# A change to a kernel

A Trainium2 kernel in Tile. Each change is traced through the code before it is run; then its result is given, and at the end why.

## The inputs

From the reference program:

~~~python
D_MODEL = 1024
BATCH = 1
SEQ = 1024
DEPTH = 2
D_INNER = 2 * D_MODEL
D_MLSTM = D_INNER // 2
D_RET = D_INNER - D_MLSTM
N_HEADS_MLSTM = 4
N_HEADS_RET = 4
HD_M = D_MLSTM // N_HEADS_MLSTM
HD_R = D_RET // N_HEADS_RET
CONV_K = 4
CHUNK = 64
EPS = 1e-6
ROPE_BASE = 10000.0
D_IN_PROJ = 5 * D_MLSTM + 2 * N_HEADS_MLSTM + 4 * D_RET
kernel_name = 'hybrid_mlstm_retention_parallel_heads'
_drawn_inputs = setup_inputs
def setup_inputs(seed: int = 0) -> dict:
    key = jax.random.key(seed)
    ks = jax.random.split(key, 16)
    f32 = jnp.float32
    x = jax.random.normal(ks[0], (BATCH, SEQ, D_MODEL), f32)
    c = jax.random.normal(ks[1], (BATCH, D_MODEL), f32)
    offset = jax.random.randint(ks[2], (BATCH, 1), 0, 4096, dtype=jnp.int32)
    positions = offset + jnp.arange(SEQ, dtype=jnp.int32)[None, :]
    w_ada = jax.random.normal(ks[3], (DEPTH, D_MODEL, 3 * D_MODEL), f32) * (0.5 * D_MODEL ** -0.5)
    b_ada = jax.random.normal(ks[4], (DEPTH, 3 * D_MODEL), f32) * 0.02
    norm_g = 1.0 + 0.02 * jax.random.normal(ks[5], (DEPTH, D_MODEL), f32)
    w_in = jax.random.normal(ks[6], (DEPTH, D_MODEL, D_IN_PROJ), f32) * (D_MODEL ** -0.5)
    conv_w = jax.random.normal(ks[7], (DEPTH, CONV_K, 2 * D_MLSTM), f32) * (CONV_K ** -0.5)
    conv_b = jax.random.normal(ks[8], (DEPTH, 2 * D_MLSTM), f32) * 0.02
    b_igate = jax.random.normal(ks[9], (DEPTH, N_HEADS_MLSTM), f32) * 0.1
    b_fgate = (jnp.linspace(3.0, 6.0, N_HEADS_MLSTM, dtype=f32)[None, :]
               + 0.1 * jax.random.normal(ks[10], (DEPTH, N_HEADS_MLSTM), f32))
    gn_m = 1.0 + 0.02 * jax.random.normal(ks[11], (DEPTH, D_MLSTM), f32)
    gn_r = 1.0 + 0.02 * jax.random.normal(ks[12], (DEPTH, D_RET), f32)
    w_out = jax.random.normal(ks[13], (DEPTH, D_INNER, D_MODEL), f32) * (D_INNER ** -0.5)
    final_g = 1.0 + 0.02 * jax.random.normal(ks[14], (D_MODEL,), f32)
    return {'x': x, 'c': c, 'positions': positions, 'w_ada': w_ada, 'b_ada': b_ada,
            'norm_g': norm_g, 'w_in': w_in, 'conv_w': conv_w, 'conv_b': conv_b,
            'b_igate': b_igate, 'b_fgate': b_fgate, 'gn_m': gn_m, 'gn_r': gn_r,
            'w_out': w_out, 'final_g': final_g}
def setup_inputs(seed=0):
    import zlib
    import numpy as np
    out = dict(_drawn_inputs(seed))
    spreads = {}
    factors = {'norm_g': 6.316,
     'conv_b': 64.0,
     'b_igate': 200.0,
     'gn_m': 22.254,
     'gn_r': 8.0,
     'final_g': 24.489}
    for name, (base, spread) in spreads.items():
        noise = np.random.default_rng([zlib.crc32(name.encode()), seed]).standard_normal(out[name].shape)
        drawn = base * np.exp(spread * noise) if base else spread * noise
        out[name] = __import__('jax').numpy.asarray(drawn.astype(out[name].dtype))
    for name, factor in factors.items():
        out[name] = (out[name] * factor).astype(out[name].dtype)
    return out
~~~

## The kernel

This version passes the check below. Parts that the changes do not touch are left out, as marked.

~~~python
import math
from contextlib import ExitStack
import numpy as np
import concourse.bass as bass
import concourse.tile as tile
from concourse import mybir
from concourse.masks import make_identity
from concourse._compat import with_exitstack
F32 = mybir.dt.float32
F32R = mybir.dt.float32r
I32 = mybir.dt.int32
AF = mybir.ActivationFunctionType
ALU = mybir.AluOpType
PSUM = bass.MemoryType.PSUM
DRAM = bass.MemoryType.DRAM
P = 128
D = 1024
T = 1024
DEPTH = 2
HD = 256
NH = 4
KT = D // P
HALF = 512
CH = 256
NCH = T // CH
EPS = 1e-6
OFF_MQ, OFF_MK, OFF_MV, OFF_MO, OFF_MZ, OFF_I = 0, 1024, 2048, 3072, 4096, 5120
OFF_RQ, OFF_RK, OFF_RV, OFF_RZ = 5128, 6152, 7176, 8200
MAG_Q = 1.5 * 2.0 ** 17
MAG_I = 1.5 * 2.0 ** 23
BIG = 1e30
NB = 59
NACC = 12
NW = 5
NR = 12
WHOLE = (0, 3)
def place(t):
    return t % 2 if t // 2 in WHOLE else 0
def span(j):
    return CH if j in WHOLE else P
GAMMA = [1.0 - 2.0 ** (-5.0 - h) for h in range(NH)]
C_FREQ = 0
C_GS = 1
C_EPS = 9
C_KS = 17
N_CONST = 29
def shape_constants():
    c = np.zeros((P, N_CONST), np.float32)
    step = np.arange(128, dtype=np.float32) * (np.float32(1.0) / np.float32(127.0))
    c[:, C_FREQ] = np.float32(1.0) / (10000.0 ** step.astype(np.float64)).astype(np.float32)
    p = np.arange(P, dtype=np.float64)
    for h in range(NH):
        for tt in range(2):
            c[:, C_GS + 2 * h + tt] = GAMMA[h] ** (-(p + 128 * tt))
            c[:, C_EPS + 2 * h + tt] = EPS * 256.0 * GAMMA[h] ** (-2.0 * (p + 128 * tt))
            c[:, C_KS + 3 * h + tt] = GAMMA[h] ** (CH - p - 128 * tt)
        c[:, C_KS + 3 * h + 2] = GAMMA[h] ** (P - p)
    return c
def two_pi_split():
    c = 1.0 / (2.0 * math.pi)
    def top(v):
        m, e = math.frexp(v)
        return math.ldexp(round(m * 4096.0) / 4096.0, e)
    c1 = top(c)
    c2 = top(c - c1)
    return c1, c2, float(np.float32(c - c1 - c2))
@with_exitstack
def tile_hybrid_trunk(ctx, tc, x, xt, c, positions, w_ada, b_ada, norm_g, w_in, w_blk, w_val, conv_w, conv_b,
                      b_igate, b_fgate, gn_m, gn_r, w_out, final_g, consts, out):
    nc = tc.nc
    V, A, G, PE, Q = nc.vector, nc.scalar, nc.gpsimd, nc.tensor, nc.sync
    x = x[0]
    out = out[0]
    cst = ctx.enter_context(tc.tile_pool(name="cst", bufs=1))
    big = ctx.enter_context(tc.tile_pool(name="big", bufs=NB))
    wrk = ctx.enter_context(tc.tile_pool(name="wrk", bufs=2))
    dpool = ctx.enter_context(tc.tile_pool(name="dram", bufs=1, space=DRAM))
    pp = ctx.enter_context(tc.tile_pool(name="pp", bufs=4, space=PSUM))
    pa = ctx.enter_context(tc.tile_pool(name="pa", bufs=4, space=PSUM))
    uid = [0]
    def nm(s):
        uid[0] += 1
        return f"{s}_{uid[0]}"
    def bt(dt=F32, n=512):
        return big.tile([P, n], dt, tag="b", name=nm("b"))
    def wt(tag, n, bufs, dt=F32):
        t = wrk.tile([P, 516 if tag == "acc" else n], dt, tag=tag, bufs=bufs, name=nm(tag))
        return t[:, 0:n] if tag == "acc" else t
    def ps_a():
        return pa.tile([P, 512], F32, tag="a", name=nm("pa"))
    def ps_x():
        return pp.tile([P, 512], F32, tag="x", bufs=2, name=nm("px"))
    def ps_z():
        return pp.tile([P, 512], F32, tag="z", bufs=2, name=nm("pz"))
    turn = [0]
    def ps_p():
        turn[0] ^= 1
        return ps_x() if turn[0] else ps_z()
    def f(ap):
        return ap.bitcast(F32)
    planned = [False]
    def late(ins):
        if planned[0]:
            tc.keep_in_program_order(ins)
        return ins
    class Later:
        def __getattr__(self, name):
            call = getattr(nc.vector, name)
            return lambda *a, **k: late(call(*a, **k))
    clock = [0]
    pending = []
    def launch(gen, delay=0, last=0):
        uid[0] += 1
        pending.append([clock[0] + delay, uid[0] + last * 1000000, gen])
    def tick():
        clock[0] += 1
        while True:
            due = [p for p in pending if p[0] <= clock[0]]
            if not due:
                return
            p = min(due, key=lambda q: (q[0], q[1]))
            try:
                p[0] = clock[0] + next(p[2])
            except StopIteration:
                pending.remove(p)
    def begin(gen):
        launch(gen, next(gen), 1)
    def drain():
        while pending:
            tick()
    def run_units(gen):
        for _ in gen:
            tick()
    def mm3(o, lt, rt, start, stop, more=False):
        PE.matmul(o, lt[0], rt[0], start=start, stop=False, skip_group_check=more)
        PE.matmul(o, lt[0], rt[1], start=False, stop=False, skip_group_check=more)
        PE.matmul(o, lt[1], rt[0], start=False, stop=stop, skip_group_check=more)
    ident = cst.tile([P, P], F32, tag="ident", name="ident")
    make_identity(nc, ident)
    ones = cst.tile([P, 1], F32, tag="ones", name="ones")
    V.memset(ones, 1.0)
    mhalf = cst.tile([P, 4], F32, tag="mhalf", name="mhalf")
    V.memset(mhalf, -0.5)
    rmask = cst.tile([P, 384], F32, tag="rmask", name="rmask")
    V.memset(rmask, 1.0)
    ones_r = cst.tile([P, P], F32R, tag="ones_r", name="ones_r")
# ... lines 147 to 149 left out
    kc = cst.tile([P, N_CONST], F32, tag="kc", name="kc")
    Q.dma_start(kc, consts)
    xdr = [dpool.tile([D, HALF], F32, name=f"xdr{i}") for i in range(2)]
    ndr = [[[dpool.tile([8, 32, HALF], F32, name=f"ndr{l}_{h}_{i}") for i in range(2)] for h in range(8)]
           for l in range(DEPTH)]
    gdr = [[[[dpool.tile([P, HALF], F32, name=f"gdr{l}_{h}_{m}_{i}") for i in range(2)] for m in range(2)]
            for h in range(8)] for l in range(DEPTH)]
    kdr = [[[dpool.tile([HD, HALF], F32, name=f"kdr{l}_{h}_{i}") for i in range(2)] for h in range(8)]
           for l in range(DEPTH)]
    qdr, kfr = ([[[dpool.tile([HD, HALF], F32, name=f"{n}{l}_{h}_{i}") for i in range(2)] for h in range(8)]
                 for l in range(DEPTH)] for n in ("qdr", "kfr"))
    vdr = [[[dpool.tile([2 * CH, HD], F32, name=f"vdr{l}_{h}_{j}") for j in range(NCH)] for h in range(8)]
           for l in range(DEPTH)]
    gbd = [dpool.tile([P, HALF], F32, name=f"gbd{i}") for i in range(2)]
    mdr = [dpool.tile([NH, T], F32, name=f"mdr{l}") for l in range(DEPTH)]
    ring = [cst.tile([P, 4 * 258], F32R, tag=f"ring{i}", name=f"ring{i}") for i in range(2)]
# ... lines 166 to 168 left out
    gsh = [cst.tile([P, 2, KT], F32, tag=f"gsh{l}", name=f"gsh{l}") for l in range(DEPTH)]
    def load_ada_rows(l):
        rows = wt("rows", P, 2)
        Q.dma_start(rows[0:8, :], norm_g[l].rearrange("(r c) -> r c", c=P))
        Q.dma_start(rows[8:32, :], b_ada[l].rearrange("(r c) -> r c", c=P))
        return rows
    def load_head_rows(l):
        rows = wt("rows", P, 2)
        Q.dma_start(rows[0:16, :], conv_b[l].rearrange("(r c) -> r c", c=P))
        Q.dma_start(rows[16:80, :], conv_w[l].rearrange("t (r c) -> (t r) c", c=P))
        Q.dma_start(rows[80:88, :], gn_m[l].rearrange("(r c) -> r c", c=P))
        Q.dma_start(rows[88:96, :], gn_r[l].rearrange("(r c) -> r c", c=P))
        bg = cst.tile([P, 1], F32, tag=f"bg{l}", name=f"bg{l}")
        Q.dma_start(bg[0:4, :], b_fgate[l].unsqueeze(1))
        Q.dma_start(bg[32:36, :], b_igate[l].unsqueeze(1))
        return rows, bg
    def ada_cols(l, rows):
        cl = cst.tile([P, P], F32, tag=f"cols{l}", name=f"cols{l}")
        bg = None
        pt = ps_a()
        PE.transpose(pt[:, 0:32], rows[0:32, :], ident[0:32, 0:32])
        V.tensor_copy(cl[:, 0:8], pt[:, 0:8])
        V.tensor_copy(cl[:, 104:128], pt[:, 8:32])
        cols[l] = (cl, bg)
# ... lines 193 to 205 left out
    def gn_col(l, h, ct):
        return cols[l][0][:, 88 + 2 * h + ct:89 + 2 * h + ct]
    cact = cst.tile([P, KT], F32, tag="cact", name="cact")
    cth = cst.tile([P, KT], F32, tag="cth", name="cth")
    def load_cact(crow):
        pt = ps_a()
        PE.transpose(pt[:, 0:8], crow[0:8, :], ident[0:8, 0:8])
        A.activation(cth, pt[:, 0:8], AF.Tanh, scale=0.5)
        V.scalar_tensor_tensor(cact, cth, 1.0, pt[:, 0:8], ALU.add, ALU.mult)
        V.tensor_scalar(cact, cact, 0.5, None, ALU.mult)
    def finish_gsh(l, k, n, psh, psc):
        cl = cols[l][0]
        V.tensor_tensor(gsh[l][:, 1, k:k + n], psh, cl[:, 104 + k:104 + k + n], ALU.add)
        t1 = wt("sm1", 4, 2)[:, 0:n]
        V.scalar_tensor_tensor(t1, psc, 1.0, cl[:, 112 + k:112 + k + n], ALU.add, ALU.add)
        V.tensor_tensor(gsh[l][:, 0, k:k + n], t1, cl[:, k:k + n], ALU.mult)
    def ada_load(l, g):
        raws = []
        for kk in range(KT):
            raw = bt()
            Q.dma_start(raw.rearrange("p (w c) -> p w c", w=2),
                        w_ada[l, kk * P:(kk + 1) * P].rearrange("p (w c) -> p w c", c=D)[:, 0:2, g * 256:(g + 1) * 256])
            raws.append(raw)
        return raws
    def ada_group(raws, acc, kks):
        for kk in kks:
            if kk == 0:
                V.tensor_scalar(acc, raws[0], cact[:, 0:1], None, ALU.mult)
            else:
                V.scalar_tensor_tensor(acc, raws[kk], cact[:, kk:kk + 1], acc, ALU.mult, ALU.add)
    def ada_sums(l, g, acc, pt):
        for which in range(2):
            for i in range(2):
                PE.matmul(pt[:, 4 * g + 2 * which + i:4 * g + 2 * which + i + 1],
                          acc[:, which * 256 + i * P:which * 256 + (i + 1) * P], ones, start=True, stop=True)
    def ada_rows(l, c0, accs):
        acc = wt("acc", 512, NACC)
        accs.append(acc)
        for k in range(KT):
            raw = wt("acc", 512, NACC)
            Q.dma_start(raw, w_ada[l, k * P:(k + 1) * P, c0:c0 + 512])
            yield 2
            if k == 0:
                late(V.tensor_scalar(acc, raw, cact[:, 0:1], None, ALU.mult))
            else:
                late(V.scalar_tensor_tensor(acc, raw, cact[:, k:k + 1], acc, ALU.mult, ALU.add))
    def ada_columns_later(l):
        cl = cols[l][0]
        for half in range(2):
# ... lines 255 to 270 left out
        for half in range(2):
# ... lines 272 to 290 left out
    def adaptive(l, gcol, gb):
        if l + 1 < DEPTH:
            yield from ada_columns_later(l + 1)
            yield from gate_cols(l, gcol)
        else:
            yield from gate_rows(l)
    def gate_cols(l, gcol):
        for half in range(2):
            accs = []
            yield from ada_rows(l, 2 * D + half * 512, accs)
            yield 2
            pt = ps_a()
            for i in range(4):
                PE.matmul(pt[:, i:i + 1], accs[0][:, i * P:(i + 1) * P], ones, start=True, stop=True)
            V.tensor_tensor(gcol[:, 4 * half:4 * half + 4], pt[:, 0:4],
                            cols[l][0][:, 120 + 4 * half:124 + 4 * half], ALU.add)
            yield 1
    def norm_scale(xt, sst, ccs=(0, 1), act_rows=(), rows=range(4)):
        for tt in rows:
            for cc in ccs:
                if tt in act_rows:
                    A.activation(xt[tt][cc], xt[tt][cc], AF.Copy, scale=sst[tt])
                else:
                    V.tensor_scalar(xt[tt][cc], xt[tt][cc], sst[tt], None, ALU.mult)
    def norm_transpose(xt, k):
        pt = ps_a()
        for tt in range(4):
            PE.transpose(pt[:, tt * P:(tt + 1) * P], xt[tt][k // 4][:, (k % 4) * P:(k % 4 + 1) * P], ident)
        return pt
    def norm_evac(l, pt, k, on_act=False):
        hf = wt("acc", 512, NACC)
        if on_act:
            A.activation(hf, pt, AF.Identity, scale=gsh[l][:, 0, k:k + 1], bias=gsh[l][:, 1, k:k + 1])
        else:
            V.tensor_scalar(hf, pt, gsh[l][:, 0, k:k + 1], gsh[l][:, 1, k:k + 1], ALU.mult, ALU.add)
        return hf
    def w_block(l, c0, p):
        return w_blk[l, (c0 - 8 * (c0 > OFF_I)) // P, p]
    def ring_load(src):
        r = wt("R", 512, NR)
        Q.dma_start(r, src)
        return r
    def high(r, h=None):
        h = wt("wH", 512, NW, F32R) if h is None else h
        A.copy(h, r)
        return h
    def low(h, r, eng=G):
        lo = wt("R", 512, NR, F32R)
        eng.tensor_tensor(lo, r, f(h), ALU.subtract)
        return lo
    def split_w(r, eng=G, h=None):
        h = high(r, h)
        return tiles4(h, low(h, r, eng))
    def tiles4(h, r):
        return [(h[:, a * P:(a + 1) * P], r[:, a * P:(a + 1) * P]) for a in range(4)]
    def load_w(l, c0):
        res = []
        for r in [ring_load(w_block(l, c0, p)) for p in range(2)]:
            res += split_w(r)
        return res
    def half_block(pt, w, hT, half, k0, k1):
        for k in range(k0, k1):
            mm3(pt, w[k], hT[k][half], k == 0, k == KT - 1)
    def proj_units(w, hT, evac):
        for half in range(2):
            pt = ps_p()
            for k0 in (0, 4):
                half_block(pt, w, hT, half, k0, k0 + 4)
                if k0:
                    evac(half, pt)
                yield
    rdr = [[dpool.tile([P, HALF], F32, name=f"rdr{i}{j}") for i in range(2)] for j in range(2)]
    def rotary_tables():
        V = Later()
# ... lines 365 to 368 left out
        for n in range(4):
# ... lines 370 to 389 left out
            parts = ((1, 0.0, tmp), (0, 0.25, a1))
            for which, sh, dst in parts:
                if sh:
                    V.tensor_scalar(turn, turn, sh, None, ALU.add)
# ... lines 394 to 396 left out
                V.tensor_scalar(dst, dst, 0.49999994, -0.49999994, ALU.min, ALU.max)
            for which, sh, dst in parts:
                Q.dma_start(rdr[which][i][:, cs], dst)
            yield 1
    def gate_raw(l):
        gr = wt("wgr", KT * 8, 1)
        Q.dma_start(gr.rearrange("p (k g) -> p k g", k=KT),
                    w_in[l, :, OFF_I:OFF_I + 8].rearrange("(k p) g -> p k g", p=P))
        return gr
    def gate_weights(gr):
        wg = (wt("cH", 516, 1, F32R)[:, 0:KT * 36], wt("cL", 516, 1, F32R)[:, 0:KT * 36])
        gr3 = gr.rearrange("p (k g) -> p k g", k=KT)
        w3 = [w.rearrange("p (k g) -> p k g", k=KT) for w in wg]
        for w in w3:
            late(A.activation(w[:, :, 4:32], ones.unsqueeze(1).to_broadcast([P, KT, 28]), AF.Copy, scale=0.0))
        for a, b in ((0, 4), (32, 0)):
            late(A.copy(w3[0][:, :, a:a + 4], gr3[:, :, b:b + 4]))
            late(V.tensor_tensor(w3[1][:, :, a:a + 4], gr3[:, :, b:b + 4], f(w3[0][:, :, a:a + 4]), ALU.subtract))
        return wg
    def gate_units(wg, hT, pgs):
        for half in range(2):
            pg = ps_a()
            for k in range(KT):
                mm3(pg[0:36, :], [w[:, k * 36:(k + 1) * 36] for w in wg], hT[k][half], k == 0, k == KT - 1)
            pgs.append(pg)
            yield
    def gate_chain(l, pgs, gt):
        V = Later()
        bg = cols[l][1]
        COL = wt("COL", 8 * 16, 1)
# ... lines 427 to 431 left out
        for half in range(2):
# ... lines 433 to 442 left out
        for half in range(2):
# ... lines 444 to 446 left out
        for half in range(2):
# ... lines 448 to 451 left out
            V.tensor_tensor(lf[0:4], lf[0:4], lfq[0:4], ALU.subtract)
            bq, br = e, wt("zt", 512, 1) if half else wt("n", 512, 1)
            yield 1
            V.tensor_tensor_scan(bq[0:4], on4[0:4], lfq[0:4], prev.get("bq", 0.0), ALU.mult, ALU.add)
# ... lines 456 to 477 left out
        for half in range(2):
# ... lines 479 to 484 left out
        ME = wt("ME", 32, 1)
# ... lines 486 to 508 left out
        V.tensor_tensor(we, we, eul4[:, :, 0:6, 0], ALU.mult)
        gt.update(C4=C4, eul4=eul4, em3=em3, wi=wi, we=we, dc=dc)
    def gate_z(src, g, sign=1.0):
        th = wt("acc", 512, NACC)
        A.activation(th, src, AF.Tanh, scale=0.5 * sign)
        V.scalar_tensor_tensor(g, th, 1.0, src, ALU.add, ALU.mult)
    def gate_o(src, g, store, sign=1.0):
        th = wt("acc", 512, NACC)
        A.activation(th, src, AF.Tanh, scale=0.5 * sign)
        V.scalar_tensor_tensor(g, th, 1.0, g, ALU.add, ALU.mult)
        late(Q.dma_start(store, g))
    def z_evac(res, m):
        def evac(half, pz):
            res[m][half] = wt("acc", 512, NACC)
            gate_z(pz, res[m][half])
        return evac
    def o_evac(res, m, store):
        def evac(half, po):
            gate_o(po, res[m][half], store[m][half])
        return evac
    def zcol(hg, m):
        return (OFF_MZ if hg < 4 else OFF_RZ) + (hg % 4) * HD + m * P
    def ocol(hg, m):
        return OFF_MO + hg * HD + m * P
# ... lines 533 to 535 left out
        def whole(pair):
            t = wt("acc", 512, NACC)
            V.tensor_tensor(t, f(pair[0]), f(pair[1]), ALU.add)
            return t
        def keep(name, t):
            pair = (bt(F32R), bt(F32R))
            split_to(pair, t)
            F[name].append(pair)
# ... lines 544 to 559 left out
    POOL_LOW = ("S1", "S3", "a22")
    PRODUCT = {"a11": ("X", "11"), "S1": ("Z", "U1"), "S2": ("X", "U2"), "a12": ("Y", "21"), "S4": ("Z", "22"),
               "S3": ("X", "U3"), "a22": ("X", "U4")}
    VNAMES = ("a12", "a11", "S2", "S1", "S3", "a22", "S4")
    def slot_order(kinds):
        slots, held = [], []
        for j, kind in enumerate(kinds):
            if kind == "v":
                slots += [(j, n, part) for n in VNAMES for part in range(2)]
                continue
            follow = j + 1 < len(kinds) and kinds[j + 1] != "v"
            slots += [(j, "a11", 0), (j, "S1", 0)] + held + [(j, "S2", 0), (j, "a12", 0)]
            slots += [(j, n, 0) for n in (("S4", "S3") if follow else ("S3", "S4", "a22"))]
            held = [(j, "a22", 0)] if follow else []
        return slots
    class Feeder:
        def __init__(self, now, jobs, slots):
            self.events, self.forms, self.now = [], {}, now
            at = [{} for _ in jobs]
            for t, (j, n, part) in enumerate(slots):
                at[j].setdefault(n, t)
            for j, add in enumerate(jobs):
                add(self, j, at[j])
            self.events.sort(key=lambda e: e[0])
            self.run()
        def run(self):
            while self.events and self.events[0][0] <= self.now:
                self.events.pop(0)[1]()
        def step(self):
            self.now += 1
            self.run()
        def take(self, j, n):
            return self.forms.pop((j, n))()
        def quad(self, blk, at, u):
            raw, r, h = {}, {}, {}
            a11, a12, a21, a22 = blk[0][0], blk[0][1], blk[1][0], blk[1][1]
            def ev(t, fn, *args):
                self.events.append((t, lambda: fn(*args)))
            def load(n, src):
                raw[n] = ring_load(src)
            def add(n, src):
                G.dma_start(raw[n], src, accum_op=ALU.add)
            def total(n, one, two):
                raw[n] = raw[one]
                V.tensor_tensor(raw[n], raw[one], raw[two], ALU.add)
            def hi(n):
                h[n] = high(raw[n])
            def lo(n, eng):
                r[n] = low(h[n], raw[n], eng)
# ... lines 609 to 628 left out
    def pair_forms(l, cols2):
        def add(feed, j, at):
            blk = [[w_block(l, c, kh) for kh in range(2)] for c in cols2]
            r, h = feed.quad(blk, at, 1)
            feed.forms.update({(j, n): lambda n=n: tiles4(h[n], r[n]) for n in at})
        return add
    def vpair_forms(l, heads):
        def add(feed, j, at):
            got = [feed.quad([[w_val[l, h, kh * 2 + kp] for kh in range(2)] for h in heads], at, 2)
                   for kp in range(2)]
            feed.forms.update({(j, n): lambda n=n: [(h[n][:, a * HD:(a + 1) * HD], r[n][:, a * HD:(a + 1) * HD])
                                                    for r, h in got for a in range(2)] for n in at})
        return add
    def pair_product(F, done, loose=False, conv=False):
        bank, keep, full = {}, {}, {}
        def halo(n, pt):
            if conv:
                V.tensor_copy(full[n][:, 0:3], pt[:, HALF - 3:HALF])
        def product(n, part, w):
# ... lines 648 to 653 left out
            with tc.high_priority():
# ... lines 655 to 658 left out
                elif n == "a12":
                    c = keep["a11"] if loose else bank["Y"]
                    V.tensor_tensor(c, bank["Y"], keep["a11"], ALU.add)
                    halo("S2", c)
                    done(0, 0, c)
                elif n == "S3":
                    V.tensor_tensor(keep["S1"], bank["X"], keep["S1"], ALU.add)
                    done(1, 1, full["S1"] if conv else keep["S1"])
                elif n == "S4":
                    V.tensor_tensor(keep["S2"], bank["Z"], keep["S2"], ALU.add)
                    done(0, 1, full["S2"] if conv else keep["S2"])
                else:
                    halo("S1", bank["X"])
                    done(1, 0, bank["X"])
        return product
    def vpair_product(l, F, heads):
        banks, keeps = [{}, {}], [{}, {}]
        def store(part, i, half, src):
            vH, vL = (wt("acc", 512, NACC, F32R) for _ in range(2))
            A.activation(vH, src, AF.Copy, scale=-1.0 if i else 1.0)
            yield 1
            if i:
                V.scalar_tensor_tensor(vL, src, -1.0, f(vH), ALU.mult, ALU.subtract)
            else:
                V.tensor_tensor(vL, src, f(vH), ALU.subtract)
            yield 1
            dst = vdr[l][heads[i]][half * 2 + part].rearrange("(i t p) c -> i p t c", i=2, p=P)
            for o, v in zip(dst, (vH, vL)):
                late(Q.dma_start(o, f(v).rearrange("p (t c) -> p t c", t=2)))
        def product(n, part, w):
            b, form = PRODUCT[n]
# ... lines 690 to 701 left out
            with tc.high_priority():
                if n == "a11":
                    c = wt("acc", 512, NACC)
                    A.copy(c, bank["X"])
                    V.tensor_tensor(c, bank["Y"], c, ALU.add)
                    launch(store(part, 0, 0, c))
                elif n in ("S1", "S2"):
                    keep[n] = wt("acc", 512, NACC)
                    A.copy(keep[n], bank[b])
                elif n == "S3":
                    V.tensor_tensor(keep["S1"], bank["X"], keep["S1"], ALU.add)
                    launch(store(part, 1, 1, keep["S1"]))
                elif n == "S4":
                    V.tensor_tensor(keep["S2"], bank["Z"], keep["S2"], ALU.add)
                    launch(store(part, 0, 1, keep["S2"]))
                else:
                    launch(store(part, 1, 0, bank["X"]))
        return product
    def z_gate(src, g, sign, store=None):
        th = wt("acc", 512, NACC)
        A.activation(th, src, AF.Tanh, scale=0.5 * sign)
        yield 1
        V.scalar_tensor_tensor(g, th, 1.0, src, ALU.add, ALU.mult)
        if store is not None:
            yield 1
            late(Q.dma_start(store, g))
    def o_gate(src, g, store, sign, wait=0):
        th = wt("acc", 512, NACC)
        A.activation(th, src, AF.Tanh, scale=0.5 * sign)
        yield 1 + wait
        V.scalar_tensor_tensor(g, th, 1.0, g, ALU.add, ALU.mult)
        yield 1
        late(Q.dma_start(store, g))
    def z_done(store):
        def done(m, half, src):
            launch(z_gate(src, wt("acc", 512, NACC), -1.0 if m else 1.0, store[m][half]))
        return done
    def zo_done(store):
        g, got = {}, {}
        def done(o, half, src):
            got[o, half] = src
            if not o:
                g[half] = wt("acc", 512, NACC)
                launch(z_gate(src, g[half], 1.0))
            if (1 - o, half) in got:
                launch(o_gate(got[1, half], g[half], store[half], -1.0, 1 - o))
        return done
    def split_to(dst, src, eng=G):
        A.copy(dst[0], src)
        eng.tensor_tensor(dst[1], src, f(dst[0]), ALU.subtract)
    def conv_chain(l, hg, which, m, half, pt):
        cl = cols[l][0]
        ct = which * 8 + hg * 2 + m
        acc = wt("acc", 512, NACC)
        o = 3 * half
        A.activation(acc, pt[:, o:o + HALF], AF.Identity, bias=cl[:, 8 + ct:9 + ct], scale=cl[:, 72 + ct:73 + ct])
        yield 1
        for d in range(1, 4):
            wcol = cl[:, 24 + 16 * (3 - d) + ct:25 + 16 * (3 - d) + ct]
            e = 0 if half else d
            V.scalar_tensor_tensor(acc[:, e:], pt[:, o + e - d:o + HALF - d], wcol, acc[:, e:], ALU.mult, ALU.add)
        yield 1
        th = wt("acc", 512, NACC)
        A.activation(th, acc, AF.Tanh, scale=0.5)
        yield 1
        V.scalar_tensor_tensor(acc, th, 1.0, acc, ALU.add, ALU.mult)
        yield 1
        spill(acc, l, hg, which, m, half)
    def k_store(src, l, hg, m, half):
        zt = wt("acc", 512, NACC)
        n = HALF - half * CH
        a = n // P
        V.transpose(zt[:, 0:n].rearrange("p (b a c) -> p a b c", a=a, c=32),
                    src[:, 0:n].rearrange("p (a b c) -> p a b c", a=a, c=32))
        late(Q.dma_start(kdr[l][hg][half][m * P:(m + 1) * P, 0:n], zt[:, 0:n]))
    def k_load(l, hg, j):
        half = j // 2
        a = 2 if half else 4
        kr = wt("acc", 512, NACC)
        src = kdr[l][hg][half].rearrange("(b i) t -> i b t", i=32)
        for tb in range(4):
            o = tb * a * 32 + (j % 2) * 64
            Q.dma_start(kr[tb * 32:(tb + 1) * 32, :].rearrange("i (b c) -> i b c", c=64), src[:, :, o:o + 64])
        return kr
    def k_split(kr, hg, j, kt, gt):
        h, ml = hg % 4, hg < 4
        k3 = kr.rearrange("p (b t c) -> p t b c", t=2, c=32)
        kH, kL = bt(F32R), bt(F32R)
        kt[j] = (kH.rearrange("p (a b) -> p a b", a=2), kL.rearrange("p (a b) -> p a b", a=2))
        for tt in range(2):
            if ml:
                s = gt["we"][:, h, 2 * j + tt:2 * j + tt + 1]
            else:
                e = C_KS + 3 * h + (tt if j in WHOLE else 2)
                s = kc[:, e:e + 1]
            dH, dL = (x[:, tt, :].rearrange("p (b c) -> p b c", c=32) for x in kt[j])
            late(A.activation(dH, k3[:, tt], AF.Copy, scale=s))
            late(V.scalar_tensor_tensor(dL, k3[:, tt], s, f(dH), ALU.mult, ALU.subtract))
    def spill(src, l, hg, which, m, half):
        dst = (kfr if which else qdr)[l][hg][half].rearrange("(a p) t -> a p t", p=P)
        if which:
            k_store(src, l, hg, m, half)
        late(Q.dma_start(dst[m], src))
    def conv_done(l, hg, which):
        late_one = []
        def one(m, half, src, delay=0):
            launch(conv_chain(l, hg, which, m, half, src), delay)
        def done(m, half, src):
            if m and half:
                late_one.append(src)
                return
            one(m, half, src)
            if m:
                one(1, 1, late_one[0], 1)
        return done
    def rot_done(l, hg, which, cosT, sinT):
        got = {}
        def chain(half):
            p0, n1 = got[0, half], got[1, half]
            for m, (one, two, op) in enumerate(((cosT, sinT, ALU.add), (sinT, cosT, ALU.subtract))):
                s, a = wt("acc", 512, NACC), wt("acc", 512, NACC)
                V.tensor_tensor(a, n1, two[half], ALU.mult)
                V.tensor_tensor(s, p0, one[half], ALU.mult)
                V.tensor_tensor(s, s, a, op)
                yield 1
                spill(s, l, hg, which, m, half)
        def done(m, half, src):
            got[m, half] = src
            if (1 - m, half) in got:
                launch(chain(half), 1 - half)
        return done
    def load_rotary(rot):
        for which in range(2):
            for i in range(2):
                t = wt("dm", 512, 2) if which == 0 else wt("nd", 516, 1) if i == 0 else bt()
                Q.dma_start(t[:, 0:HALF], rdr[which][i])
                A.activation(t[:, 0:HALF], t[:, 0:HALF], AF.Sin, scale=2.0 * math.pi)
                rot[which].append(t[:, 0:HALF])
    busy = [False]
    TABLE = ("q0 k0 d0 t0", "", "v0", "Q0 K0 m0 d1", "s0 k1", "S0", "m1 q1 K1", "v1", "Q1", "V001 t1", "S1 k2 q2", "U01",
             "s1 d2 K2", "v2 Q2", "V10 U2 m2", "S2", "t2 d3", "V11 U3 k3", "s2 q3", "v3 K3", "Q3 m3", "V20 U4",
             "S3", "", "V21 U5", "", "", "", "V30", "V31", "")
    RELEASE = 22
    def attention(l, hg, gt):
        h, ml = hg % 4, hg < 4
        W = HD + 2 if ml else HD
        sds = [None] * NCH
        nrm = [None] * NCH
        st = {"state": None, "cf": None}
        qs, kx, kt, vs = ([None] * NCH for _ in range(4))
        raws = {}
        def load_qk(what, j):
            if j < NCH:
                raw = raws[what, j] = wt("acc", 512, NACC)
                dr = kfr if what == "k" else qdr
                Q.dma_start(raw.rearrange("p (a t) -> p a t", a=2),
                            dr[l][hg][j // 2].rearrange("(a p) t -> p a t", p=P)[:, :, (j % 2) * CH:(j % 2 + 1) * CH])
        def split_qk(what, j):
            if j < NCH:
                raw = raws.pop((what, j))
                t = wt("q", 1024, 2, F32R) if what == "q" else wt("kc", 1024, 1, F32R)
                (kx if what == "k" else qs)[j] = t
                split_to((t[:, 0:512], t[:, 512:1024]), raw)
        def load_v(j):
            if j < NCH:
                r = ring3[taken[0] % 2]
                taken[0] += 1
                Q.dma_start(f(r[:, :, 0:HD]), vdr[l][hg][j].rearrange("(a p) c -> p a c", p=P))
                vs[j] = (r[:, 0:2], r[:, 2:4])
        dms = {}
        def dm_load(j):
            if ml and j < NCH:
                dm = dms[j] = wt("dm", 512, 2)[:, 0:384]
                Q.dma_start(dm[:, 0:256], mdr[l][h:h + 1, j * CH:(j + 1) * CH].to_broadcast([P, CH]))
                if j in WHOLE:
                    Q.dma_start(dm[:, 256:384], mdr[l][h:h + 1, j * CH + P:(j + 1) * CH].to_broadcast([P, P]))
        def dm_make(j):
            if ml and j < NCH:
                dm = dms[j]
                for tt, (a, b) in enumerate(((0, 256), (256, 384)) if j in WHOLE else ((0, 128), (128, 256))):
                    late(G.affine_select(dm[:, a:b], dm[:, a:b], [[1, b - a]], ALU.is_ge, BIG, base=0, channel_multiplier=-1))
                    late(A.activation(dm[:, a:b], dm[:, a:b], AF.Exp, scale=-1.0, bias=gt["C4"][:, 2 * j + tt, 0, h:h + 1]))
        def piece(t, i, dt, a, n):
            o = i * 512 + dt * CH + a
            return t[:, o:o + n]
        def diagonal(pd, j, tt):
            for dt in range(2):
                qd = qs[j].rearrange("p (i m t) -> p i m t", i=2, m=2)[:, :, dt, tt * P:(tt + 1) * P]
                for i in range(2):
                    PE.matmul(pd, piece(kx[j], i, dt, tt * P, P), qd, start=dt == 0 and i == 0,
                              stop=dt == 1 and i == 1)
        def scores(j):
            dmat = dms.pop(j) if ml else rmask
            ps = ps_a()
            sd = wt("acc", 512, NACC)
            sc = [gt["eul4"][:, h, 2 * j + tt, 0:1] if ml else
                  kc[:, C_GS + 2 * h + place(2 * j + tt):C_GS + 2 * h + place(2 * j + tt) + 1] for tt in range(2)]
            if j in WHOLE:
# ... lines 900 to 929 left out
        def update(tiles):
# ... lines 931 to 937 left out
            for dt in range(2):
# ... lines 939 to 945 left out
                else:
                    dec = gt["dc"][:, h, tiles[0] - 2:tiles[0] - 1] if ml else float(np.float32(GAMMA[h] ** P))
                    V.scalar_tensor_tensor(cf[:, dt, 0:W], cf[:, dt, 0:W], dec, pu[:, 0:W], ALU.mult, ALU.add)
            st["state"] = new
# ... lines 950 to 953 left out
        def values(j, tts):
# ... lines 955 to 971 left out
            for tt in tts:
                pi = None
                if j > 0:
# ... lines 975 to 981 left out
                    if ml:
                        A.activation(nd3[:, tt, 0:W], pi[:, 0:W], AF.Copy,
                                     scale=gt["wi"][:, h, 2 * j + tt - 2:2 * j + tt - 1])
                acc = not ml and j > 0
                po = pi if acc else ahead[tt] if j == 0 else ps_a()
# ... lines 987 to 992 left out
                if ml:
                    if j > 0:
                        launch(gather(nd3[:, tt, 0:W], po[:, 0:W]), 1)
                    else:
                        A.copy(nd3[:, tt, 0:W], po[:, 0:W])
# ... lines 998 to 1000 left out
            if not ml:
                launch(normalise(j, tts, src), 1)
            elif tts[-1] == 1:
                launch(normalise(j, (0, 1), [nd3[:, tt, 0:HD] for tt in range(2)]), 1)
        def gather(nd, po):
            V.tensor_tensor(nd, po, nd, ALU.add)
            return
            yield
        def normalise(j, tts, src):
# ... lines 1010 to 1017 left out
            if ml:
                den = st["nd"][:, :, HD]
                r = wt("qd", 2, 2)
                V.scalar_tensor_tensor(r, den, -1.0, den, ALU.mult, ALU.max)
                V.tensor_tensor(r, r, gt["em3"][:, h, 2 * j:2 * j + 2], ALU.max)
                V.scalar_tensor_tensor(va, r, EPS, r, ALU.mult, ALU.mult)
                V.tensor_tensor(va, va, mv3[:, :, 1], ALU.add)
# ... lines 1025 to 1030 left out
            nmu = wt("nmu", 2, 2)[:, 0:n]
            late(V.scalar_tensor_tensor(nmu, mv3[:, a:b, 0], -1.0, rs, ALU.mult, ALU.mult))
            for i, tt in enumerate(tts):
                late(A.activation(nrm[j][:, tt, :], src[tt], AF.Identity, scale=rs[:, i:i + 1], bias=nmu[:, i:i + 1]))
            if tts[-1] == 1:
                yield 1
                yield from finish(j)
        def finish(j):
            half = j // 2
            z = wt("zt", 512, 1)
            late(V.transpose(z.rearrange("p (b t c) -> p t b c", b=8, c=32), nrm[j].rearrange("p a (b c) -> p a b c", c=32)))
            yield 1
            for tb in range(4):
                src = z[tb * 32:(tb + 1) * 32, :].rearrange("p (b t) -> p b t", b=8)
                o = tb * P + (j % 2) * 64
                late(Q.dma_start(ndr[l][hg][half][:, :, o:o + 64].rearrange("b j t -> j b t"), src))
        krs = {}
        def kt_load(j):
            krs[j] = k_load(l, hg, j)
        def kt_split(j):
            k_split(krs.pop(j), hg, j, kt, gt)
        def run(what):
            op, a = what[0], [int(x) for x in what[1:]]
# ... lines 1054 to 1084 left out
        def __init__(self, l):
            self.l, self.yT, self.fetched, self.ready = l, [None] * 16, [], []
            self.todo = [(half, cc, k) for half in range(2) for cc in range(2) for k in (*range(8, 16), *range(8))]
        def fetch(self, n=1):
            for half, cc, k in self.todo[:n]:
                raw = ring_load(w_out[self.l, k * P:(k + 1) * P, cc * 512:(cc + 1) * 512])
                yr = gr = None
                if cc == 0:
                    hg, ct = k // 2, k % 2
                    yr, gr = wt("acc", 512, NACC), wt("acc", 512, NACC)
                    Q.dma_start(yr, ndr[self.l][hg][half].rearrange("b j t -> (b j) t")[ct * P:(ct + 1) * P])
                    Q.dma_start(gr, gdr[self.l][hg][ct][half])
                self.fetched.append((cc, k, raw, yr, gr))
            del self.todo[:n]
        def make(self, n=1):
            for cc, k, raw, yr, gr in self.fetched[:n]:
                if cc == 0:
                    hg, ct = k // 2, k % 2
                    g4 = gr.rearrange("p (a b c) -> p a b c", a=4, c=32)
                    V.tensor_tensor(g4, yr.rearrange("p (b a c) -> p a b c", a=4, c=32), g4, ALU.mult)
                    y2 = (bt(F32R), bt(F32R))
                    gn = gn_col(self.l, hg, ct)
                    A.activation(y2[0], gr, AF.Copy, scale=gn)
                    V.scalar_tensor_tensor(y2[1], gr, gn, f(y2[0]), ALU.mult, ALU.subtract)
                    self.yT[k] = y2
                wH = high(raw)
                self.ready.append((self.yT[k], (wH, low(wH, raw, G if cc else V))))
            del self.fetched[:n]
        def take(self):
            self.make(2 - len(self.ready))
            self.fetch(3 - len(self.fetched))
            return self.ready.pop(0)
    def out_units(l, half, cc, loads, evac, alone=0):
        banks = [ps_a() if cc else ps_p() for _ in range(4)]
        def product(k, piece, i):
            y, w = piece
            if l == 0:
                cs = slice(i * P, (i + 1) * P)
                mm3(banks[i], (w[0][:, cs], w[1][:, cs]), y, k == 0, k == 15)
            else:
                ts = slice(i * P, (i + 1) * P)
                mm3(banks[i], (y[0][:, ts], y[1][:, ts]), w, k == 0, k == 15)
# ... lines 1127 to 1160 left out
    def keep_rows(half, xn):
        def keep(ct):
            z = wt("acc", 512, NACC)
            V.transpose(z.rearrange("p (b c) -> p b c", c=32), xn[ct].rearrange("p (b c) -> p b c", c=32))
            Q.dma_start(xdr[half][ct * P:(ct + 1) * P, :], z)
        return keep
    def residual_rows(half, cc, tt):
        xr = bt()
        src = xdr[half].rearrange("(g i) (b j) -> b i g j", i=32, j=32)[:, :, cc * 16:(cc + 1) * 16, :]
        for b in range(4):
            Q.dma_start(xr[b * 32:(b + 1) * 32, :].rearrange("i (g j) -> i g j", j=32), src[4 * tt + b])
        return xr
    def residual_later(half, cc, ready):
        for tt in range(4):
            yield 2
            ready.append(residual_rows(half, cc, tt))
    def row_evac(gb, xnew, ss, done=None, ready=()):
        def evac(half, cc, tt, bank):
            xr = ready[tt] if done else residual_rows(half, cc, tt)
            tmp = wt("acc", 512, NACC)
            V.tensor_tensor(tmp, bank, gb[cc], ALU.mult)
            V.tensor_tensor(xr, xr, tmp, ALU.add)
            xnew[tt][cc] = xr
            if done and tt:
                done(tt - 1)
            A.activation(tmp, xr, AF.Square, accum_out=ss[:, tt, cc:cc + 1])
            if done:
                roots[tt] = final_root(ss, tt)
                if tt == 3:
                    done(tt)
        return evac
    def new_ss():
        return cst.tile([P, 8], F32, tag="ss", bufs=2, name=nm("ss")).rearrange("p (a b) -> p a b", a=4)
    def row_rstd(ss, tag, rows=(0, 1, 2, 3)):
        n = len(rows)
        s = cst.tile([P, 4], F32, tag=tag, bufs=2, name=nm("s"))[:, 0:n]
        V.tensor_tensor(s, ss[:, rows[0]:rows[-1] + 1, 0], ss[:, rows[0]:rows[-1] + 1, 1], ALU.add)
        rs = cst.tile([P, 4], F32, tag=tag + "r", bufs=2, name=nm("rs"))
        V.tensor_scalar(s, s, 1.0 / D, EPS, ALU.mult, ALU.add)
        G.tensor_tensor(rs[:, 0:n], s, mhalf[:, 0:n], ALU.pow)
        return [rs[:, tt:tt + 1] for tt in range(n)]
    def norm_later(l, xn, sq, hT, half, keep, gaps):
# ... lines 1203 to 1206 left out
        s = cst.tile([P, 4], F32, tag="nrm", bufs=2, name=nm("s"))
        rs = cst.tile([P, 4], F32, tag="nrmr", bufs=2, name=nm("rs"))
# ... lines 1209 to 1218 left out
        R = bt()
# ... lines 1220 to 1229 left out
    def final_scale(xn, rs, tt, half, fg):
        row = half * 4 + tt
        for cc in range(2):
            if cc:
                V.scalar_tensor_tensor(xn[tt][cc], xn[tt][cc], rs, fg[1], ALU.mult, ALU.mult)
            else:
                A.activation(xn[tt][cc], xn[tt][cc], AF.Copy, scale=rs)
            store = A if row == 7 and cc == 0 else Q
            store.dma_start(out[row * P:(row + 1) * P, cc * 512:(cc + 1) * 512], xn[tt][cc])
    roots = {}
    def final_root(ss, tt):
        s, rs = (cst.tile([P, 4], F32, tag=t, bufs=2, name=nm(t))[:, 0:1] for t in ("nrm", "nrmr"))
        V.tensor_scalar(s, ss[:, tt, 0:1], ss[:, tt, 1:2], EPS * D, ALU.add, ALU.add)
        G.tensor_tensor(rs, s, mhalf[:, 0:1], ALU.pow)
        return rs
    def final_later(xn, ss, half, fg):
        for tt in range(4):
            yield 2
            final_scale(xn, final_root(ss, tt), tt, half, fg)
    def gains_later(xn, fg):
        for tt in range(4):
            yield 2
            V.tensor_tensor(xn[tt][0], xn[tt][0], fg[0], ALU.mult)
# ... lines 1253 to 1256 left out
    def load_x(half):
        xt = [[bt() for _ in range(2)] for _ in range(4)]
        for tt in range(4):
            row = half * 4 + tt
            for cc in range(2):
                Q.dma_start(xt[tt][cc], x[row * P:(row + 1) * P, cc * 512:(cc + 1) * 512])
        return xt
    def w_raw(col, p):
        return ring_load(w_block(0, col, p))
# ... lines 1266 to 1287 left out
    for l in range(DEPTH):
        gt = {}
        gp = [[None, None], [None, None]]
        wf = [[], [], []]
# ... lines 1292 to 1298 left out
        def first(half, k, parts=(0, 1)):
            hH, hL = hT[k][half]
            for i, w in enumerate(wf):
                if 0 in parts:
                    if k == 0:
                        pf[i][half] = ps_p() if i < 2 else ps_a()
                    PE.matmul(pf[i][half], w[k][0], hH, start=k == 0, stop=False)
                    PE.matmul(pf[i][half], w[k][1], hH, start=False, stop=False)
            for i, w in enumerate(wf):
                if 1 in parts:
                    PE.matmul(pf[i][half], w[k][0], hL, start=False, stop=k == KT - 1)
# ... lines 1310 to 1394 left out
        for half in range(2):
# ... lines 1396 to 1398 left out
        if l == 0:
            for r in ring3:
                late(A.activation(r[:, :, HD:HD + 2], ident[:, 0:8].rearrange("p (a c) -> p a c", a=4), AF.Copy,
                                  scale=0.0))
                late(A.copy(r[:, 0:2, HD:HD + 1], rmask[:, 254:256].unsqueeze(2)))
        F = {}
        launch(build_forms(hT, F))
        run_units(gate_units(wg, hT, pgs))
        launch(gate_chain(l, pgs, gt), 1)
        if l == 0:
            launch(rotary_tables(), 7)
            ada_cols(1, load_ada_rows(1))
            head_cols(1, load_head_rows(1))
# ... lines 1412 to 1415 left out
        plan = ("v45 v67 z4 q4 k4 z5 q5 k5 v01 q6 k6 q7 z6 k7 q0 a10 k0 v23 q1 k1 a11 q2 k2 q3 a20 k3 z7 a21 a30 a31",
                "v45 z4 q4 k4 q5 k5 v67 q6 k6 z5 q7 k7 v01 q0 k0 z6 a10 q1 k1 v23 q2 k2 a11 q3 k3 a20 z7 a21 a30 a31")[l]
        jobs = [(w[0], [int(d) for d in w[1:]]) for w in plan.split()]
        def job_forms(job):
            what, arg = job
            if what == "v":
                return vpair_forms(l, arg)
            if what in "za":
                h = arg[0]
                c = (zcol(h, 0), zcol(h, 1)) if what == "z" else (zcol(h, arg[1]), ocol(h, arg[1]))
                return pair_forms(l, c)
            h, which = arg[0], what == "k"
            c = ((OFF_RK if which else OFF_RQ) if h > 3 else (OFF_MK if which else OFF_MQ)) + h % 4 * HD
            return pair_forms(l, (c, c + P))
        slots = slot_order([what for what, _ in jobs])
        feed = Feeder(-1, [job_forms(j) for j in jobs], slots)
        launch(adaptive(l, gcol, gb), 2 if l else 30)
        def job_product(what, arg):
            h = arg[0]
            if what == "v":
                return vpair_product(l, F, arg)
            if what == "z":
                return pair_product(F, z_done(gdr[l][h]))
            if what == "a":
                return pair_product(F, zo_done(gdr[l][h][arg[1]]))
            which = int(what == "k")
            if h == 4 and not which:
                load_rotary(rot)
            if h > 3:
                return pair_product(F, rot_done(l, h, which, *rot), True)
            return pair_product(F, conv_done(l, h, which), conv=True)
        going, forms, left = {}, {}, {}
        loads = OutLoads(l)
        for j, n, part in slots:
            left[j] = left.get(j, 0) + 1
        for j, n, part in slots:
            if j not in going:
                going[j] = job_product(*jobs[j])
            feed.step()
            if part == 0:
                forms[j] = feed.take(j, n)
            going[j](n, part, forms[j])
            tick()
            if sum(left.values()) == 5:
                loads.fetch(2)
            elif sum(left.values()) == 3:
                loads.make()
            left[j] -= 1
            if left[j] == 0 and jobs[j][0] == "k":
                launch(attention(l, jobs[j][1][0], gt), 4, 1)
        nhT = [[None, None] for _ in range(KT)]
        if l == DEPTH - 1:
            fg = []
            for i in range(2):
                gb.append(bt())
                Q.dma_start(gb[i], gbd[i])
            for cc in range(2):
                t = bt()
                Q.dma_start(t, final_g[cc * 512:(cc + 1) * 512].unsqueeze(0).to_broadcast([P, 512]))
                V.tensor_scalar(t, t, math.sqrt(D), None, ALU.mult)
                fg.append(t)
        for half in range(2):
            if l < DEPTH - 1:
                xn, sq = [None] * KT, bt()
                keep = keep_rows(half, xn)
                evac = column_evac(gcol, xn, sq, keep)
                run_units(out_units(l, half, 0, loads, evac))
                run_units(out_units(l, half, 1, loads, evac, 2 if half else 0))
                launch(norm_later(l + 1, xn, sq, nhT, half, keep, (1, 2, 0) if half else (3, 3, 11)))
                continue
            xn = [[None, None] for _ in range(4)]
            ss = new_ss()
            run_units(out_units(l, half, 0, loads, row_evac(gb, xn, ss)))
            launch(gains_later(xn, fg))
            if half == 0:
                run_units(out_units(l, half, 1, loads, row_evac(gb, xn, ss)))
                launch(final_later(xn, ss, half, fg))
            else:
                ready = []
                launch(residual_later(1, 1, ready))
                last = row_evac(gb, xn, ss, lambda tt: final_scale(xn, roots[tt], tt, 1, fg), ready)
                run_units(out_units(l, half, 1, loads, last, 4))
        hT = nhT
_INS = ['x', 'xt', 'c', 'positions', 'w_ada', 'b_ada', 'norm_g', 'w_in', 'w_blk', 'w_val', 'conv_w', 'conv_b', 'b_igate', 'b_fgate',
        'gn_m', 'gn_r', 'w_out', 'final_g']
_OUTS = [((1, T, D), 'float32')]
def kernel(**inputs):
    import numpy as _np
    import concourse.bacc as _bacc
    from concourse.bass_utils import run_bass_kernel_spmd as _run
    nc = _bacc.Bacc("TRN2", target_bir_lowering=False, num_devices=1, dynamic_dma_scratch_size=1024)
    arrays, args = {}, []
# ... lines 1508 to 1512 left out
    for name in _INS:
        a = _np.ascontiguousarray(laid[name] if name in laid else inputs[name])
        arrays[f"in_{name}_dram"] = a
        args.append(nc.dram_tensor(f"in_{name}_dram", a.shape, mybir.dt.from_np(a.dtype), kind="ExternalInput").ap())
    a = shape_constants()
    arrays["in_consts_dram"] = a
    args.append(nc.dram_tensor("in_consts_dram", a.shape, mybir.dt.from_np(a.dtype), kind="ExternalInput").ap())
    for i, (shape, dtype) in enumerate(_OUTS):
        dt = mybir.dt.from_np(_np.dtype(dtype))
        args.append(nc.dram_tensor(f"out_{i}_dram", shape, dt, kind="ExternalOutput").ap())
# ... lines 1523 to 1528 left out
~~~

## The check

Each version is built for the chip and then run in the instruction-level simulator with its race detector on. The run must end, and the outputs must be finite and agree with the reference within bounds. A version can fail by a data race, a semaphore race, a deadlock, NaN or inf, wrong values, a read of memory that it has not written, or a refusal by the build. The simulator fills memory that was never written with NaN and refuses most reads of bytes that still belong to an earlier tile. Tile gives a tile its slot at its first write; tiles of one tag take their slots in the order in which the code first writes them, while other ready work may be reordered; a deadlock over slots is found when the kernel is built.

## Change 1, to the kernel above

~~~diff
--- before.py
+++ after.py
@@ -766,14 +766,14 @@
         yield 1
         V.scalar_tensor_tensor(acc, th, 1.0, acc, ALU.add, ALU.mult)
         yield 1
-        spill(acc, l, hg, which, m, half)
+        yield from spill(acc, l, hg, which, m, half)
     def k_store(src, l, hg, m, half):
         zt = wt("acc", 512, NACC)
         n = HALF - half * CH
         a = n // P
         V.transpose(zt[:, 0:n].rearrange("p (b a c) -> p a b c", a=a, c=32),
                     src[:, 0:n].rearrange("p (a b c) -> p a b c", a=a, c=32))
-        late(Q.dma_start(kdr[l][hg][half][m * P:(m + 1) * P, 0:n], zt[:, 0:n]))
+        return lambda: late(Q.dma_start(kdr[l][hg][half][m * P:(m + 1) * P, 0:n], zt[:, 0:n]))
     def k_load(l, hg, j):
         half = j // 2
         a = 2 if half else 4
@@ -799,8 +799,10 @@
             late(V.scalar_tensor_tensor(dL, k3[:, tt], s, f(dH), ALU.mult, ALU.subtract))
     def spill(src, l, hg, which, m, half):
         dst = (kfr if which else qdr)[l][hg][half].rearrange("(a p) t -> a p t", p=P)
+        store = k_store(src, l, hg, m, half) if which else None
+        yield 1
         if which:
-            k_store(src, l, hg, m, half)
+            store()
         late(Q.dma_start(dst[m], src))
     def conv_done(l, hg, which):
         late_one = []
@@ -824,7 +826,8 @@
                 V.tensor_tensor(s, p0, one[half], ALU.mult)
                 V.tensor_tensor(s, s, a, op)
                 yield 1
-                spill(s, l, hg, which, m, half)
+                done = spill(s, l, hg, which, m, half)
+                launch(done, next(done))
         def done(m, half, src):
             got[m, half] = src
             if (1 - m, half) in got:
~~~

### Trace

1. The hunks, in order.
 - `conv_chain`: last line becomes `yield from spill(...)`.
 - `k_store`: transposes into `zt` (tag "acc", 12 slots) as before, but returns a lambda holding the `kdr` store.
 - `spill`: becomes a generator. It calls `k_store`, yields 1, then issues the `kdr` store and the `kfr`/`qdr` store.
 - `rot_done.chain`: `done = spill(...)`, then `launch(done, next(done))`.
 No shape, PSUM bank or tag size changes.

2. Are the generators driven properly? In `conv_chain`, `yield from` passes the 1 to `tick`, and the resumed half runs one tick later. In `chain`, `next(done)` runs the transpose and returns 1, and `launch` queues the rest. The local `done` in `chain` does not shadow the outer `done`, which belongs to `rot_done`. The lambda captures `zt`, `m`, `n`, `half` per call. These close at those lines.

3. Operands: the same `V.transpose` and the same `Q.dma_start` calls are used. The stored tile `src` must stay unmodified during the extra tick. In `conv_chain` nothing follows the spill; in `chain`, the second `m` allocates fresh `s, a`. Closed.

4. Who reads the stores? `load_qk` reads `qdr`/`kfr`, both row blocks (`"(a p) t -> p a t"`), and `k_load` reads `kdr`. Tile derives dependencies from program order, so each store must be traced before its load. Does the extra tick keep that?

5. Rotary head: let the k job's `a22` be handled at clock c. `done(1,0)` launches `chain(0)` with delay 1. `tick` makes the clock c+1: m=0 arithmetic. At c+2: m=0 spill starts, m=1 arithmetic. At c+3: m=0 stores, m=1 transpose. At c+4: m=1 stores. `launch(attention(...), 4, 1)` follows that tick, at clock c+1, so it is due at c+5. The stores precede. Closed for heads 4 to 7.

6. Convolution head: at clock c, `a22` calls `done(1,0)`, launching `one(1,0)` and `one(1,1)` with delay 1. The tick to c+1 runs the bias activation in both. Taps run at c+2, Tanh at c+3, the product at c+4, spill entry at c+5. Formerly the stores came at c+5 as well, and attention, due at c+5 with `last=1` adding 1000000 to its key, ran after them in that tick. Now c+5 holds only the transpose, and the stores come at c+6. Attention may run at c+5, ahead of the stores for m=1, both halves.

7. Does attention load at once? Its driving lines and `run` are partly left out. The first entry of `TABLE` is "q0 k0 d0 t0", and the printed helpers `load_qk`, `dm_load` and `kt_load` fit these; `busy` and `RELEASE = 22` suggest one head waits for another. Could that wait always cover the missing tick?

8. Slots of layer 0, from `slot_order`: the `a22` of k4 is at 50, k5 69, k6 99, k7 120, k0 139, k1 169, k2 190. Due clocks are these plus 5: 55, 74, 104, 125, 144, 174, 195. With about 22 ticks per release, starts are 55, 77, 104, 126, 148, then k1 at 174, since the previous release is near 170. Head 1 then does not wait: it loads at 174, while its m=1 stores are traced at 175.

9. Correction on k0: its start near 148 lies after its stores at 145, so head 0 of layer 0 is covered by the wait. In layer 1, `a22` of k4, k5, k6, k7, k0 is at 36, 48, 78, 97, 127. Starts are about 41, 63, 85, 107; release is near 129, so k0 begins at its due clock 132, and its stores come at 133. The miss occurs there too. This pace is an inference from `TABLE` and `RELEASE`.

10. What is read? `kfr[l][hg][0]` and `kdr[l][hg][0]` have distinct DRAM tiles per layer and head. Rows 128 to 255 (m=1) have no other writer. A load traced before the store gets no dependency on it except write-after-read, so the load always comes first and reads unwritten DRAM, filled with NaN. This is an ordered wrong read rather than a race.

11. "acc" pressure: two `zt` and two `src` tiles are held one tick longer, while attention may request three loads in that tick. A full 12-slot rotation blocked by a later Q store would be a deadlock. The live total depends on left-out lines, so it remains possible only.

12. Ranking: the early load of m=1 k rows follows from the printed clocks whenever a conv head's attention is not held back, as the counts show for head 1 of layer 0. Slot deadlock ranks below. The forecast is a read of never-written DRAM, with NaN downstream as its other face.

Verdict before the run: it reads memory that it has not written, or goes out of bounds (chance of passing: 10 in 100).

### Result

The version produced NaN or inf.

~~~text
NonfiniteError: kfr0_1_0_253 has 32768 nan elements, 50%
~~~

## Trying a fix

Step 8 found it: `kfr0_1_0` is layer 0, head 1, half 0, and 32768 is the 128 by 256 m=1 block of one 256 by 256 `load_qk` read. The m=1 store must again be traced by c+5; starting attention later would instead shift its `ndr` results towards `OutLoads.fetch`.

~~~diff
--- before.py
+++ after.py
@@ -766,5 +766,4 @@
         yield 1
         V.scalar_tensor_tensor(acc, th, 1.0, acc, ALU.add, ALU.mult)
-        yield 1
         yield from spill(acc, l, hg, which, m, half)
     def k_store(src, l, hg, m, half):
~~~

The product and the transpose now share c+4, and the stores follow at c+5, where the `last=1` key puts attention behind them. The store still lags its transpose by a tick, and the rotary path already stores by c+4. The new risk is "acc" pressure: each `zt` holds one of 12 slots from c+4 to c+5, and the rotary stores still hold theirs longer than in the kernel. A slot deadlock is possible but less likely than a pass. Chance of passing: 75 in 100.

The patched version passed the check.

The run confirms that storing by c+5 again removes the unwritten read and that the slots suffice; it was not run on a chip. It cures the fault: the store precedes attention's load. It gives up the tick between product and transpose in `conv_chain`, but keeps the one before the stores. That a later attention shifts `ndr` results towards `OutLoads.fetch` rests partly on left-out lines.

## Why change 1 failed

Tile's dependencies follow the order in which the code issues accesses, here set by `tick`'s sort and the delays. The key `last=1` puts attention behind work due in the same tick only. In the original kernel that key sufficed, since the stores were issued in attention's first tick.

A chip would be harmed too: by the code's order the load comes before the store, so it would use whatever DRAM held (not run).

The trace in hindsight. The forecast was right in cause; the check reports the unwritten read as NaN, which step 12 named as its other face. Steps 6, 8 and 10 decided it.

Step 6 says "launching `one(1,0)` and `one(1,1)` with delay 1", which is false if it is read of both: `one(m, half, src)` has delay 0, and only the second has 1. Both still first run at c+1. Step 2 says that the local `done` in `chain` does not shadow the outer `done`; inside `chain` it does, but harmlessly, because `chain` never uses the outer one and does not rebind it.

The slot counts 50, 69, 99, 120, 139, 169, 190 and 36, 48, 78, 97, 127 recount correctly.

Steps 7 to 9 guessed the pace of left-out `run`; the result supports head 1 of layer 0, while layer 1 stays unseen. Step 11's slot doubt is answered by change 1 itself: a deadlock over slots is found when the kernel is built, and change 1 was built and came to NaN in the simulator. The patched version, which still holds each `zt` a tick longer than the kernel and on the rotary path `src` too, also builds.

To carry over. When a yield is added to a generator whose stores another generator loads, recount both in scheduler ticks, including the tie-break within one tick, and for the consumer that is not held back by an earlier one.
